# A change to a kernel

A Trainium2 kernel in Tile. Each change is traced through the code before it is run; then its result is given, and at the end why.

## The inputs

From the reference program:

~~~python
D_MODEL = 1024
BATCH = 1
SEQ = 512
DEPTH = 1
HEAD_DIM = 64
N_Q_HEADS = 16
N_KV_HEADS = 4
GROUP = N_Q_HEADS // N_KV_HEADS
ATTN_WIDTH = N_Q_HEADS * HEAD_DIM
KV_WIDTH = N_KV_HEADS * HEAD_DIM
WINDOW = 128
BLOCK = 128
CONV_CH = D_MODEL
CONV_WIDTH = 31
D_FF = 4 * D_MODEL
N_BUCKETS = 32
MAX_DISTANCE = 128
EPS = 1e-6
NEG = -1e30
Q_END = ATTN_WIDTH
K_END = Q_END + KV_WIDTH
V_END = K_END + KV_WIDTH
GLU_END = V_END + 2 * CONV_CH
IN_WIDTH = GLU_END + 2 * D_MODEL
kernel_name = "hybrid_swa_sink_conformer_gated_block"
_drawn_inputs = setup_inputs
def setup_inputs(seed: int = 0) -> dict:
    key = jax.random.key(seed)
    ks = jax.random.split(key, 20)
    f32 = jnp.float32
    def nrm(k, shape, scale):
        return jax.random.normal(k, shape, f32) * scale
    L = DEPTH
    return {
        "x": nrm(ks[0], (BATCH, SEQ, D_MODEL), 1.0),
        "norm_mix_g": 1.0 + nrm(ks[1], (L, D_MODEL), 0.02),
        "w_in": nrm(ks[2], (L, D_MODEL, IN_WIDTH), D_MODEL ** -0.5),
        "q_norm_g": 1.0 + nrm(ks[3], (L, HEAD_DIM), 0.02),
        "k_norm_g": 1.0 + nrm(ks[4], (L, HEAD_DIM), 0.02),
        "attn_sinks": nrm(ks[5], (L, N_Q_HEADS), 0.5),
        "rel_bias": nrm(ks[6], (N_BUCKETS, N_Q_HEADS), 0.5),
        "w_attn_o": nrm(ks[7], (L, ATTN_WIDTH, D_MODEL), ATTN_WIDTH ** -0.5),
        "w_dw": nrm(ks[8], (L, CONV_WIDTH, CONV_CH), CONV_WIDTH ** -0.5),
        "b_dw": nrm(ks[9], (L, CONV_CH), 0.02),
        "conv_ln_g": 1.0 + nrm(ks[10], (L, CONV_CH), 0.02),
        "conv_ln_b": nrm(ks[11], (L, CONV_CH), 0.02),
        "w_conv_out": nrm(ks[12], (L, CONV_CH, D_MODEL), CONV_CH ** -0.5),
        "w_out": nrm(ks[13], (L, D_MODEL, D_MODEL), D_MODEL ** -0.5),
        "norm_mlp_g": 1.0 + nrm(ks[14], (L, D_MODEL), 0.02),
        "w_ff1": nrm(ks[15], (L, D_MODEL, D_FF), D_MODEL ** -0.5),
        "w_ff2": nrm(ks[16], (L, D_FF, D_MODEL), D_FF ** -0.5),
    }
def setup_inputs(seed=0):
    import zlib
    import numpy as np
    out = dict(_drawn_inputs(seed))
    spreads = {}
    factors = {'norm_mix_g': 6.096,
     'q_norm_g': 8.0,
     'k_norm_g': 8.0,
     'attn_sinks': 41.795,
     'b_dw': 14.329,
     'conv_ln_g': 29.256,
     'conv_ln_b': 28.194,
     'norm_mlp_g': 8.787}
    for name, (base, spread) in spreads.items():
        noise = np.random.default_rng([zlib.crc32(name.encode()), seed]).standard_normal(out[name].shape)
        drawn = base * np.exp(spread * noise) if base else spread * noise
        out[name] = __import__('jax').numpy.asarray(drawn.astype(out[name].dtype))
    for name, factor in factors.items():
        out[name] = (out[name] * factor).astype(out[name].dtype)
    return out
~~~

## The kernel

This version passes the check below. Parts that the changes do not touch are left out, as marked.

~~~python
from contextlib import ExitStack
import concourse.bass as bass
import concourse.tile as tile
from concourse import mybir
from concourse.masks import make_identity
from concourse._compat import with_exitstack
F32 = mybir.dt.float32
F32R = mybir.dt.float32r
I32 = mybir.dt.int32
AF = mybir.ActivationFunctionType
ALU = mybir.AluOpType
AX = mybir.AxisListType
PSUM = bass.MemoryType.PSUM
DRAM = bass.MemoryType.DRAM
P = 128
S = 512
NT = 4
D = 1024
KD = 8
HD = 64
NQ = 16
NG = 4
GRP = 4
CW = 31
PAD = CW - 1
DFF = 4096
EPS = 1e-6
NEG = -1e30
Q_END = 1024
K_END = 1280
V_END = 1536
A_END = 2560
GLU_END = 3584
GA_END = 4608
UNIT0 = 42
END = 152
RATES = ((16, 1.0), (42, 1.7), (152, 1.3), (1e9, 1.8))
WARM = 18
EARLY = 3
ENG = mybir.EngineType
START_ENGINES = {ENG.PE, ENG.DVE, ENG.Activation, ENG.Pool}
SIDE = 4
LINE = 256
LEAD = 128
SROW = 264
RSQRT_MAGIC = float(0x5F3759DF)
# ... lines 47 to 69 left out
):
    nc = tc.nc
    ve, se, ge, pe = nc.vector, nc.scalar, nc.gpsimd, nc.tensor
    x = x[0]
    w_in, w_attn_o, w_conv_out = w_in[0], w_attn_o[0], w_conv_out[0]
    w_out, w_ff1, w_ff2 = w_out[0], w_ff1[0], w_ff2[0]
    lead = ctx.enter_context(tc.tile_pool(name="lead", bufs=1))
    lead.tile([P, LEAD // 4], F32, name="lead")
    wp = ctx.enter_context(tc.tile_pool(name="wp", bufs=3))
    keep = ctx.enter_context(tc.tile_pool(name="keep", bufs=1))
    sm = ctx.enter_context(tc.tile_pool(name="sm", bufs=2))
    sm.tile([P, LEAD // 4], F32, name="even", bufs=1)
    dr = ctx.enter_context(tc.tile_pool(name="dr", bufs=1, space=DRAM))
    ident = keep.tile([P, P], F32, name="ident")
    make_identity(nc, ident)
    ident_r = keep.tile([P, P], F32R, name="ident_r")
    ve.tensor_copy(ident_r, ident)
    ones = keep.tile([P, P], F32, name="ones")
    ge.memset(ones, 1.0 / D)
    def bc(ap, n):
        return ap.partition_broadcast(n)
    def whole_lines(pool, p, w, name, **kw):
        full = -(-4 * w // LINE) * LINE // 4
        return pool.tile([p, full], F32, name=name, **kw)[:, 0:w]
    def rsqrt(ms, w, tag):
        y = sm.tile([P, w], F32, name=f"y_{tag}", tag=f"y{w}")
        a = sm.tile([P, w], F32, name=f"a_{tag}", tag=f"a{w}")
        yi = y.bitcast(I32)
        ve.tensor_scalar(out=yi, in0=ms.bitcast(I32), scalar1=1, scalar2=None, op0=ALU.logical_shift_right)
        ve.tensor_scalar(out=yi, in0=yi, scalar1=-1.0, scalar2=RSQRT_MAGIC, op0=ALU.mult, op1=ALU.add)
        for _ in range(3):
            ve.tensor_tensor(out=a, in0=y, in1=y, op=ALU.mult)
            ve.scalar_tensor_tensor(out=a, in0=a, scalar=-0.5, in1=ms, op0=ALU.mult, op1=ALU.mult)
            ve.scalar_tensor_tensor(out=y, in0=a, scalar=1.5, in1=y, op0=ALU.add, op1=ALU.mult)
        return y
# ... lines 105 to 107 left out
    def rsqrt_root(y, ms, w, tag):
        a = sm.tile([P, w], F32, name=f"a_{tag}", tag=f"a{w}")
        ve.reciprocal(y, y)
        ve.tensor_tensor(out=a, in0=y, in1=y, op=ALU.mult)
        ve.scalar_tensor_tensor(out=a, in0=a, scalar=-0.5, in1=ms, op0=ALU.mult, op1=ALU.mult)
        ve.scalar_tensor_tensor(out=y, in0=a, scalar=1.5, in1=y, op0=ALU.add, op1=ALU.mult)
        return y
    def rsqrt_pool(ss, n, w, tag):
        ms = sm.tile([P, w], F32, name=f"ms_{tag}", tag=f"ms{w}")
        y = sm.tile([P, w], F32, name=f"y_{tag}", tag=f"y{w}")
        a = sm.tile([P, w], F32, name=f"a_{tag}", tag=f"a{w}")
        yi = y.bitcast(I32)
        ge.tensor_scalar(out=ms, in0=ss, scalar1=1.0 / n, scalar2=EPS, op0=ALU.mult, op1=ALU.add)
        ge.tensor_scalar(out=yi, in0=ms.bitcast(I32), scalar1=-0.5, scalar2=RSQRT_MAGIC, op0=ALU.mult, op1=ALU.add)
# ... lines 122 to 127 left out
    def mean_eps(ss, n, w, tag):
        ms = sm.tile([P, w], F32, name=f"ms_{tag}", tag=f"ms{w}")
        ve.tensor_scalar(out=ms, in0=ss, scalar1=1.0 / n, scalar2=EPS, op0=ALU.mult, op1=ALU.add)
        return ms
    def split(raw_ap, shape, name, lo_eng, hi_fn=se.copy):
        wh = wp.tile(shape, F32R, name=f"wh_{name}", tag="wh")
        wl = wp.tile(shape, F32R, name=f"wl_{name}", tag="wl")
        hi_fn(wh, raw_ap)
        lo_eng.tensor_tensor(out=wl, in0=raw_ap, in1=wh.bitcast(F32), op=ALU.subtract)
        return wh, wl
    def stationary_tiles(w, c0, n_tiles, name, lo_eng=None):
        for ch in range(n_tiles // 2):
            raw = wp.tile([P, KD, 256], F32, name=f"raw_{name}_{ch}", tag="raw", bufs=2)
            cols = slice(c0 + ch * 256, c0 + ch * 256 + 256)
            for kh in range(2):
                nc.sync.dma_start(
                    raw[:, 4 * kh:4 * kh + 4, :],
                    w[512 * kh:512 * kh + 512, cols].rearrange("(k p) c -> p k c", p=P),
                )
            for j in range(2):
                yield split(raw[:, :, j * P:(j + 1) * P], [P, KD, P], f"{name}_{ch}_{j}", lo_eng or ge)
    def moving_pieces(w, r0, nk, c0, width, name, lo_eng=None):
        kk = 1024 // width
        for ch in range(nk // (2 * kk)):
            raw = wp.tile([P, 2 * kk, width], F32, name=f"rawm_{name}_{ch}", tag="raw", bufs=2)
            for j in range(2):
                r = r0 + (ch * 2 + j) * kk * P
                nc.sync.dma_start(
                    raw[:, j * kk:(j + 1) * kk, :],
                    w[r:r + kk * P, c0:c0 + width].rearrange("(k p) c -> p k c", p=P),
                )
            for j in range(2):
                yield split(raw[:, j * kk:(j + 1) * kk, :], [P, kk, width], f"{name}_{ch}_{j}", lo_eng or ge)
    def mm_T(ps, wh, wl, ah, al, cols=slice(0, S), nk=KD):
        for k in range(nk):
            pe.matmul(ps, wh[:, k, :], ah[:, k, cols], start=(k == 0), stop=False)
            pe.matmul(ps, wh[:, k, :], al[:, k, cols], start=False, stop=False)
            pe.matmul(ps, wl[:, k, :], ah[:, k, cols], start=False, stop=(k == nk - 1))
    def mm_M(ps, ah, al, wh, wl, first, last):
        pe.matmul(ps, ah, wh, start=first, stop=False)
        pe.matmul(ps, ah, wl, start=False, stop=False)
        pe.matmul(ps, al, wh, start=False, stop=last)
    def transpose_split(ps_pool, src, dst_h, dst_l, t, tag, pt="tr"):
        for half in range(2):
            tp = ps_pool.tile([P, 4, P], F32, name=f"tp_{tag}_{half}", tag=pt)
            for j in range(4):
                k = half * 4 + j
                pe.transpose(tp[:, j, :], src[half][:, j * P:(j + 1) * P], ident)
            hs = dst_h[:, half * 4:half * 4 + 4, t * P:(t + 1) * P]
            se.copy(hs, tp)
            ve.tensor_tensor(out=dst_l[:, half * 4:half * 4 + 4, t * P:(t + 1) * P],
                             in0=tp, in1=hs.bitcast(F32), op=ALU.subtract)
    gp = ExitStack()
    gpool = gp.enter_context(tc.tile_pool(name="gpool", bufs=1))
    p1, p2, pps = ExitStack(), ExitStack(), ExitStack()
    att = p1.enter_context(tc.tile_pool(name="att", bufs=1))
    aux = ctx.enter_context(tc.tile_pool(name="aux", bufs=2, space=PSUM))
    ps1 = pps.enter_context(tc.tile_pool(name="ps1", bufs=2, space=PSUM))
    warm = ps1.tile([P, P], F32, name="warm", tag="s")
    for _ in range(WARM):
        pe.matmul(warm, ident, ident, start=True, stop=True)
    def load_x(t):
        xt_t = keep.tile([P, D], F32, name=f"x_{t}", tag="at", bufs=4)
        nc.sync.dma_start(xt_t, x[t * P:(t + 1) * P, :])
        return xt_t
    def load_kv(raw, c0, kh):
        nc.sync.dma_start(raw[:, 4 * kh:4 * kh + 4, :],
                          w_in[512 * kh:512 * kh + 512, c0:c0 + 256].rearrange("(k p) c -> p k c", p=P))
    xt = [load_x(0)]
    gmix = att.tile([P, D], F32, name="gmix", tag="pt", bufs=3)
    kw_raw = wp.tile([P, KD, 256], F32, name="raw_k", tag="raw", bufs=2)
# ... lines 199 to 202 left out
    vw_raw = wp.tile([P, KD, 256], F32, name="raw_v", tag="raw", bufs=2)
# ... lines 204 to 206 left out
    rows = att.tile([P, D], F32, name="rows", tag="qraw", bufs=2)
    rb_sink = whole_lines(keep, P, LINE // 4, "rb_sink")
    rb = rb_sink[0:32, 16:16 + NQ]
    oh = sm.tile([32, P], F32, name="oh", tag="osb", bufs=1)
    gq = keep.tile([P, HD], F32, name="gq")
    gk = keep.tile([P, HD], F32, name="gk")
# ... lines 213 to 215 left out
    nc.sync.dma_start(nsink, bc(attn_sinks[0], P))
    nc.sync.dma_start(rows[0:CW, :], w_dw[0])
    nc.sync.dma_start(rows[CW:CW + 1, :], b_dw)
    nc.sync.dma_start(rows[CW + 1:CW + 2, :], conv_ln_g)
    nc.sync.dma_start(rows[CW + 2:CW + 3, :], conv_ln_b)
    nc.sync.dma_start(rb, rel_bias)
    nc.sync.dma_start(oh, onehot)
    uTh = keep.tile([P, KD, S], F32R, name="uTh", tag="act", bufs=2)
    uTl = keep.tile([P, KD, S], F32R, name="uTl", tag="act", bufs=2)
    kTh = gpool.tile([P, NG, S], F32R, name="kTh", tag="kT", bufs=2)
    kTl = gpool.tile([P, NG, S], F32R, name="kTl", tag="kT", bufs=2)
    vv = att.tile([P, NT, NG, 2 * HD], F32R, name="vv")
    kraw = att.tile([P, NT, 256], F32, name="kraw", tag="s4", bufs=2)
    ssk = sm.tile([P, 16], F32, name="ssk", tag="ss16")
    kw = [gpool.tile([P, KD, 256], F32R, name=f"kw{i}", tag="gate", bufs=2) for i in range(2)]
    def heads_raw(ps, raw, ss, t):
        se.copy(raw[:, t, :], ps)
        sq = sm.tile([P, 256], F32, name="sq", tag="sq", bufs=1)
        se.activation(sq, ps, AF.Square)
        return lambda: ve.tensor_reduce(out=ss[:, 4 * t:4 * t + 4], in_=sq.rearrange("p (h d) -> p h d", d=HD),
                                        axis=AX.X, op=ALU.add)
    def proj_token(ps, t, pieces):
        kk = pieces[0][0].shape[1]
        for k in range(KD):
            wh, wl = pieces[k // kk]
            mm_M(ps, uTh[:, k, t * P:(t + 1) * P], uTl[:, k, t * P:(t + 1) * P],
                 wh[:, k % kk, :], wl[:, k % kk, :], k == 0, k == KD - 1)
    us = {}
    def x_square(t, ss):
        us[t] = att.tile([P, D], F32, name=f"u_{t}", tag="pt", bufs=3)
        se.activation(us[t], xt[t], AF.Square, accum_out=ss)
        se.activation(root[t], ss, AF.Sqrt, scale=1.0 / D, bias=epsc)
    def x_scale(t, rs):
        ve.scalar_tensor_tensor(out=us[t], in0=xt[t], scalar=rs, in1=gmix, op0=ALU.mult, op1=ALU.mult)
    def x_trans(t):
        transpose_split(ps1, (us[t][:, 0:S], us[t][:, S:D]), uTh, uTl, t, f"u{t}")
    def hi_lo(dst, raw, j, hi_fn, lo_eng):
        ks = slice(4 * j, 4 * j + 4)
        hi_fn(dst[0][:, ks, :], raw[:, ks, :])
        return lambda: lo_eng.tensor_tensor(out=dst[1][:, ks, :], in0=raw[:, ks, :],
                                            in1=dst[0][:, ks, :].bitcast(F32), op=ALU.subtract)
    def tok_proj(t, w, name):
        ps = ps1.tile([P, 256], F32, name=f"ps_{name}_{t}", tag="mm")
        for k in range(KD):
            ah, al = uTh[:, k, t * P:(t + 1) * P], uTl[:, k, t * P:(t + 1) * P]
            pe.matmul(ps, ah, w[0][:, k, :], start=(k == 0), stop=False)
            pe.matmul(ps, al, w[0][:, k, :], start=False, stop=False)
        yield
        for k in range(KD):
            pe.matmul(ps, uTh[:, k, t * P:(t + 1) * P], w[1][:, k, :], start=False, stop=(k == KD - 1))
        yield ps
    def k_proj(t):
        *_, ps = tok_proj(t, kw, "k")
        return heads_raw(ps, kraw, ssk, t)
    def v_proj(t):
        steps = tok_proj(t, vw, "v")
        next(steps)
        yield
        pv = next(steps).rearrange("p (g d) -> p g d", d=HD)
        vh = vv[:, t, :, 0:HD]
        se.copy(vh, pv)
        yield
        ve.tensor_tensor(out=vv[:, t, :, HD:2 * HD], in0=pv, in1=vh.bitcast(F32), op=ALU.subtract)
        yield
    vw = [att.tile([P, KD, 256], F32R, name=f"vw{i}", tag="qT", bufs=2) for i in range(2)]
    ss0 = sm.tile([P, 1], F32, name="ss0", tag="ss1")
    ss1 = sm.tile([P, 1], F32, name="ss1", tag="ss1")
    ss2 = sm.tile([P, 2], F32, name="ss2")
    roots = sm.tile([P, NT], F32, name="roots")
    root = [roots[:, t:t + 1] for t in range(NT)]
    events = []
    def at(pos, fn, *args):
        events.append((pos, len(events), fn, args))
    NR = CW + 3
    wcol = whole_lines(keep, P, KD * NR, "wcol").rearrange("p (k n) -> p k n", n=NR)
    lnh = eps_ln[:, 16:16 + KD * 2].rearrange("p (k n) -> p k n", n=2)
    rel = att.tile([NQ, 3 * P], F32, name="rel", tag="bias")
    rel_d = dr.tile([NQ, 3 * P], F32, name="rel_d")
    def columns():
        wc_ps = ps1.tile([P, KD, NR], F32, name="wc_ps", tag="s")
        for k in range(KD):
            pe.transpose(wc_ps[:, k, :], rows[0:NR, k * P:(k + 1) * P], ident[0:NR, 0:NR])
        rel_ps = ps1.tile([P, P], F32, name="rel_ps", tag="s")
        pe.matmul(rel_ps[0:NQ, :], rb, oh, start=True, stop=True)
        ve.memset(rel, NEG)
        ve.tensor_copy(wcol, wc_ps)
        ve.tensor_scalar(out=wcol[:, :, 0:CW], in0=wc_ps[:, :, 0:CW], scalar1=0.5, scalar2=None, op0=ALU.mult)
        ve.tensor_scalar(out=lnh, in0=wc_ps[:, :, CW + 1:CW + 3], scalar1=0.5, scalar2=None, op0=ALU.mult)
        ve.tensor_copy(rel[:, P:2 * P], rel_ps[0:NQ, :])
        nc.sync.dma_start(rel_d, rel)
    def rep(ap, n):
        return ap.unsqueeze(2).to_broadcast([P, 16, n])
    biases = {}
    def load_bias(g):
        b = biases[g] = att.tile([P, GRP, 2 * P], F32, name=f"bias_{g}", tag="bias")
        nc.sync.dma_start(b, bass.AP(tensor=rel_d.tensor, offset=rel_d.offset + g * GRP * 3 * P,
                                     ap=[[1, P], [3 * P, GRP], [1, 2 * P]]))
    k2 = {}
    k3 = kraw.rearrange("p t (g d) -> p (t g) d", d=HD)
    def k_norm():
        ve.scalar_tensor_tensor(out=gk, in0=gk, scalar=HD ** -0.5, in1=gq, op0=ALU.mult, op1=ALU.mult)
        ve.tensor_scalar(out=nsink, in0=nsink, scalar1=-1.0, scalar2=None, op0=ALU.mult)
        rk = rsqrt(mean_eps(ssk, HD, 16, "k"), 16, "k")
        ve.tensor_tensor(out=k3, in0=k3, in1=rep(rk, HD), op=ALU.mult)
        ve.tensor_tensor(out=k3, in0=k3, in1=gk.unsqueeze(1).to_broadcast([P, 16, HD]), op=ALU.mult)
    def k_hi(j):
        if j == 0:
            k2["h"] = att.tile([P, 16, 2, HD], F32R, name="k2h", tag="qs")
            k2["l"] = gpool.tile([P, 16, 2, HD], F32R, name="k2l", tag="gate", bufs=2)
        se.copy(k2["h"][:, :, j, :], k3)
    def k_lo(j):
        ge.tensor_tensor(out=k2["l"][:, :, j, :], in0=k3, in1=k2["h"][:, :, j, :].bitcast(F32), op=ALU.subtract)
    def k_stage(nm, dst, g):
        tp = ps1.tile([P, S], F32R, name=f"ktp_{nm}{g}", tag="tr")
        for t in range(NT):
            pe.transpose(tp[:, t * P:(t + 1) * P],
                         k2[nm][:, t * NG + g].rearrange("p a d -> p (a d)"), ident_r)
        se.copy(dst[:, g, :], tp.bitcast(F32))
# ... lines 334 to 342 left out
    T_SHAPE, Q_SHAPE = [P, KD, P], [P, 4, 256]
    uses = []
    chunks = []
    pieces = {}
    def chunk(name, w, c0):
        chunks.append((name, w, c0))
        return len(chunks) - 1
    def use(ch, j, shape, b0, b1):
        uses.append((ch, j, shape, b0, b1))
        return len(uses) - 1
    raws = {}
    def load(ch):
        name, w, c0 = chunks[ch]
        raw = raws[ch] = wp.tile([P, KD, 256], F32, name=f"raw_{name}", tag="raw", bufs=2)
        for kh in range(2):
            nc.sync.dma_start(raw[:, 4 * kh:4 * kh + 4, :],
                              w[512 * kh:512 * kh + 512, c0:c0 + 256].rearrange("(k p) c -> p k c", p=P))
    def piece_of(u):
        ch, j, shape, _, _ = uses[u]
        return raws[ch][:, :, j * P:(j + 1) * P] if shape is T_SHAPE else raws[ch][:, 4 * j:4 * j + 4, :]
    def split_hi(u):
        ch, j, shape, _, _ = uses[u]
        n = f"{chunks[ch][0]}_{j}"
        pieces[u] = (wp.tile(shape, F32R, name=f"wh_{n}", tag="wh"), wp.tile(shape, F32R, name=f"wl_{n}", tag="wl"))
        se.copy(pieces[u][0], piece_of(u))
    def split_lo(u):
        ge.tensor_tensor(out=pieces[u][1], in0=piece_of(u), in1=pieces[u][0].bitcast(F32), op=ALU.subtract)
    pool_of = {"mm": ps1}
    def T_tile(u, b, name, ah, al, evac, *args, late=0.2):
        cell = {}
        def step(i):
            if i == 0:
                cell["ps"] = pool_of["mm"].tile([P, S], F32, name=f"ps_{name}", tag="mm")
            ps, (wh, wl) = cell["ps"], pieces[u]
            if b == WO:
                for k in range(4 * (i % 2), 4 * (i % 2) + 4):
                    if i < 2:
                        pe.matmul(ps, wh[:, k, :], ah(k), start=(k == 0), stop=False)
                        pe.matmul(ps, wl[:, k, :], ah(k), start=False, stop=False)
                    else:
                        pe.matmul(ps, wh[:, k, :], al(k), start=False, stop=(k == KD - 1))
                return
            for k in (2 * i, 2 * i + 1):
                pe.matmul(ps, wh[:, k, :], ah(k), start=(k == 0), stop=False)
                pe.matmul(ps, wh[:, k, :], al(k), start=False, stop=False)
                pe.matmul(ps, wl[:, k, :], ah(k), start=False, stop=(k == KD - 1))
        for i in range(4):
            at(b + i, step, i)
        at(b + 4 + late, lambda: evac(cell["ps"], *args))
    def u_h(k):
        return uTh[:, k, :]
    def u_l(k):
        return uTl[:, k, :]
    hh = [None] * KD
    ready = [0] * KD
    cps, side = {}, {}
    csum = gpool.tile([P, S], F32, name="csum")
    def glu_gate(ps, ct):
        h = hh[ct] = gpool.tile([P, PAD + S], F32, name=f"h_{ct}", tag="h", bufs=KD)
        ge.memset(h[:, 0:PAD], 0.0)
        se.activation(h[:, PAD:], ps, AF.Tanh, scale=0.5)
    def glu_value(ps, ct):
        h = hh[ct]
        ve.scalar_tensor_tensor(out=h[:, PAD:], in0=h[:, PAD:], scalar=1.0, in1=ps, op0=ALU.add, op1=ALU.mult)
    attnT = [None] * NG
    qTs, state = {}, {}
    def q_step(g, us_, t, i):
        if i == 0:
            if t == 0:
                state["qraw", g] = att.tile([P, NT, 256], F32, name=f"qraw_{g}", tag="qraw", bufs=2)
                state["ssq", g] = sm.tile([P, 16], F32, name=f"ssq_{g}", tag="ss16")
            state["ps"] = ps1.tile([P, 256], F32, name=f"ps_q{g}_{t}", tag="mm")
        ps = state["ps"]
        for k in range(4 * i, 4 * i + 4):
            wh, wl = pieces[us_[k // 4]]
            mm_M(ps, uTh[:, k, t * P:(t + 1) * P], uTl[:, k, t * P:(t + 1) * P],
                 wh[:, k % 4, :], wl[:, k % 4, :], k == 0, k == KD - 1)
        if i == 1:
            state["sum", g, t] = heads_raw(ps, state["qraw", g], state["ssq", g], t)
    def q_sum(g, t):
        state["sum", g, t]()
    def q_root(g):
        state["rq", g] = rsqrt_pool(state["ssq", g], HD, 16, f"q{g}")
    def q_scale(g):
        q3 = state["qraw", g].rearrange("p t (h d) -> p (t h) d", d=HD)
        ge.tensor_tensor(out=q3, in0=q3, in1=rep(state["rq", g], HD), op=ALU.mult)
    def q_hi(g):
        qs = att.tile([P, 16, 2, HD], F32R, name=f"qs_{g}", tag="qs")
        qTs[g] = [qs, None]
        se.copy(qs[:, :, 0, :], state["qraw", g].rearrange("p t (h d) -> p (t h) d", d=HD))
    def q_lo(g):
        qs = qTs[g][0]
        ge.tensor_tensor(out=qs[:, :, 1, :], in0=state["qraw", g].rearrange("p t (h d) -> p (t h) d", d=HD),
                         in1=qs[:, :, 0, :].bitcast(F32), op=ALU.subtract)
    def q_stage(g, h):
        qs = qTs[g][0]
        if h == 0:
            qTs[g][1] = att.tile([P, GRP, NT, P], F32R, name=f"qT_{g}", tag="qT", bufs=2)
        tp = ps1.tile([P, NT, P], F32R, name=f"qtp_{g}{h}", tag="tr")
        for t in range(NT):
            pe.transpose(tp[:, t, :], qs[:, t * GRP + h].rearrange("p a d -> p (a d)"), ident_r)
        se.copy(qTs[g][1][:, h], tp.bitcast(F32)[:, :, ::-1])
    ta, tcv = [], []
    def gate_tiles(name, tag, res):
        tiles = [gpool.tile([P, NG, S], F32, name=f"{name}_{i}", tag=tag, bufs=2) for i in range(2)]
        res += [tiles[m // 4][:, m % 4, :] for m in range(KD)]
    def gate(ps, res, m):
        se.activation(res[m], ps, AF.Tanh, scale=0.5)
    b = 0
    def glu_pair(c):
        nonlocal b
        cg, ca = chunk(f"g{c}", w_in, A_END + 256 * c), chunk(f"a{c}", w_in, V_END + 256 * c)
        for j in range(2):
            ct = 2 * c + j
            T_tile(use(cg, j, T_SHAPE, b, b + 4), b, f"g_{ct}", u_h, u_l, glu_gate, ct)
            T_tile(use(ca, j, T_SHAPE, b + 4, b + 8), b + 4, f"a_{ct}", u_h, u_l, glu_value, ct)
            ready[ct] = b + 8.5
            b += 8
    def q_group(g):
        nonlocal b
        cq = chunk(f"q{g}", w_in, 256 * g)
        us_ = [use(cq, j, Q_SHAPE, b, b + 8) for j in range(2)]
        for t in range(NT):
            for i in range(2):
                at(b + 2 * t + i, q_step, g, us_, t, i)
            at(b + 2 * t + 2.8, q_sum, g, t)
        b += 8
        at(b + 1.5, q_root, g)
        at(b + 1.6, q_scale, g)
        p = max(b + 5.5, 24 * (g - 1) + 42.2)
        at(p, q_hi, g)
        at(p + 1.2, q_lo, g)
    for part in ((glu_pair, 0), (q_group, 0), (q_group, 1), (glu_pair, 1), (q_group, 2), (glu_pair, 2), (q_group, 3),
                 (glu_pair, 3)):
        part[0](part[1])
    for name, c0, tag, res in (("ta", GLU_END, "gate", ta), ("tc", GA_END, "kT", tcv)):
        at(b + 3.9, gate_tiles, name, tag, res)
        for m in range(0, KD, 2):
            cw = chunk(f"{name}{m // 2}", w_in, c0 + P * m)
            for j in range(2):
                T_tile(use(cw, j, T_SHAPE, b, b + 4), b, f"{name}_{m + j}", u_h, u_l, gate, res, m + j)
                b += 4
    aTh, mT = {}, {}
    def wo_evac(ps, m):
        ve.scalar_tensor_tensor(out=ta[m], in0=ta[m], scalar=1.0, in1=ps, op0=ALU.add, op1=ALU.mult)
    def wc_evac(ps, m):
        ve.scalar_tensor_tensor(out=ps, in0=tcv[m], scalar=1.0, in1=ps, op0=ALU.add, op1=ALU.mult)
        ve.tensor_tensor(out=ps, in0=ta[m], in1=ps, op=ALU.add)
        se.activation(mT["h"][:, m, :], ps, AF.Copy, scale=0.5)
        ve.scalar_tensor_tensor(out=mT["l"][:, m, :], in0=ps, scalar=0.5, in1=mT["h"][:, m, :].bitcast(F32),
                                op0=ALU.mult, op1=ALU.subtract)
    def a_h(k):
        return aTh["t"][:, k, :]
    def a_l(k):
        return aTh["l"][:, k, :]
    def s_h(k):
        return lnv["sTh"][:, k, :]
    def s_l(k):
        return lnv["sTl"][:, k, :]
    lnv = {}
    WO, WC = b, b + 4 * KD
    for name, w, ah, al, evac in (("wo", w_attn_o, a_h, a_l, wo_evac), ("wc", w_conv_out, s_h, s_l, wc_evac)):
        for m in range(0, KD, 2):
            cw = chunk(f"{name}{m // 2}", w, P * m)
            for j in range(2):
                T_tile(use(cw, j, T_SHAPE, b, b + 4), b, f"{name}_{m + j}", ah, al, evac, m + j)
                b += 4
    last_of = {}
    for u, (ch, j, _, b0, b1) in enumerate(uses):
        if u >= 3:
            at(uses[u - 3][4] + 0.25, split_hi, u)
            at(uses[u - 3][4] + 0.4, split_lo, u)
            last_of[ch] = uses[u - 3][4] + 0.45
        else:
            last_of[ch] = -3
    for ch in range(2, len(chunks)):
        at(last_of[ch - 2], load, ch)
    def sink(g, t):
        nm = f"{g}{t}"
        state[g, t] = (att.tile([P, GRP, SROW], F32, name=f"s_{nm}", tag="s4", bufs=2),
                       sm.tile([P, GRP], F32, name=f"negm_{nm}", tag="negm"),
                       sm.tile([P, GRP], F32, name=f"l_{nm}", tag="l4"),
                       sm.tile([P, GRP], F32, name=f"r_{nm}", tag="r4"), [None, None])
        se.copy(state[g, t][0][:, :, 2 * P], nsink[:, GRP * g:GRP * g + GRP])
    def score(g, t, hp):
        lo = P if t == 0 else 0
        qT = qTs[g][1]
        sp = state[g, t][4][hp] = ps1.tile([P, 2, 2 * P], F32, name=f"sp_{g}{t}{hp}", tag="s")
        for j in range(2):
            h = 2 * hp + j
            c0, c1 = (t - 1) * P + lo, (t + 1) * P
            pe.matmul(sp[:, j, lo:], qT[:, h, t, :], kTh[:, g, c0:c1], start=True, stop=False)
            pe.matmul(sp[:, j, lo:], qT[:, h, t, :], kTl[:, g, c0:c1], start=False, stop=True)
    def score_max(g, t, hp):
        lo = P if t == 0 else 0
        s4, negm, _, _, sps = state[g, t]
        for j in range(2):
            h = 2 * hp + j
            ve.tensor_tensor_reduce(out=s4[:, h, lo:2 * P], in0=sps[hp][:, j, lo:], in1=biases[g][:, h, lo:],
                                    scale=-1.0, scalar=nsink[:, GRP * g + h:GRP * g + h + 1],
                                    op0=ALU.add, op1=ALU.min, accum_out=negm[:, h:h + 1])
    def score_exp(g, t, hp):
        lo = P if t == 0 else 0
        s4, negm, l4, _, _ = state[g, t]
        for h in (2 * hp, 2 * hp + 1):
            se.activation(s4[:, h, lo:2 * P + 1], s4[:, h, lo:2 * P + 1], AF.Exp, bias=negm[:, h:h + 1], scale=-1.0,
                          accum_out=l4[:, h:h + 1])
    def score_root(g, t):
        ve.reciprocal(state[g, t][3], state[g, t][2])
    def score_norm(g, t):
        lo = P if t == 0 else 0
        s4, _, _, r4, _ = state[g, t]
        ge.tensor_tensor(out=s4[:, :, lo:2 * P], in0=s4[:, :, lo:2 * P],
                         in1=r4.unsqueeze(2).to_broadcast([P, GRP, 2 * P - lo]), op=ALU.mult)
    def prob(g, t, kb):
        if kb == (t == 0):
            state["p", g, t] = tuple(att.tile([P, 2, S], F32R, name=f"pT{n}_{g}{t}", tag="pt", bufs=3) for n in "hl")
        tp = state["tp", g, t, kb] = ps1.tile([P, S], F32, name=f"ptp_{g}{t}{kb}", tag="tr")
        for h in range(GRP):
            pe.transpose(tp[:, h * P:(h + 1) * P], state[g, t][0][:, h, kb * P:(kb + 1) * P], ident)
    def prob_hi(g, t, kb):
        se.copy(state["p", g, t][0][:, kb, :], state["tp", g, t, kb])
    def prob_lo(g, t, kb):
        pTh, pTl = state["p", g, t]
        ve.tensor_tensor(out=pTl[:, kb, :], in0=state["tp", g, t, kb], in1=pTh[:, kb, :].bitcast(F32),
                         op=ALU.subtract)
    def value(g, t):
        pTh, pTl = state["p", g, t]
        op = state["op", g, t] = ps1.tile([P, GRP // 2, 2, P], F32, name=f"op_{g}{t}", tag="tr")
        opf = op.rearrange("p a b q -> p (a b q)")
        for kb in range(t == 0, 2):
            pe.matmul(opf, vv[:, t - 1 + kb, g, :], pTh[:, kb, :], start=(kb == (t == 0)), stop=False)
        for kb in range(t == 0, 2):
            pe.matmul(opf, vv[:, t - 1 + kb, g, :], pTl[:, kb, :], start=False, stop=(kb == 1))
    def value_low(g, t):
        osb = state["osb", g, t] = sm.tile([HD, GRP // 2, 2, P], F32, name=f"osb_{g}{t}", tag="osb", bufs=1)
        se.copy(osb, state["op", g, t][HD:P])
    def value_sum(g, t):
        if t == 0:
            attnT[g] = keep.tile([P, 2, S], F32, name=f"attnT_{g}", tag="at", bufs=4)
        op, osb = state["op", g, t], state["osb", g, t]
        for par in range(2):
            ve.tensor_tensor(out=attnT[g][par * HD:(par + 1) * HD, :, t * P:(t + 1) * P],
                             in0=op[0:HD, :, par, ::-1], in1=osb[:, :, par, ::-1], op=ALU.add)
    for g in range(NG):
        if g:
            at(24 * g + 40.3, load_bias, g)
        for h, p in enumerate((34.5, 35.6, 40.5, 41.6) if g else (38.5, 39.5, 40.5, 41.6)):
            at(24 * g + p, q_stage, g, h)
        for t in range(NT):
            u0 = UNIT0 + 6 * (NT * g + t)
            at(u0 + 1.9, sink, g, t)
            for hp in range(2):
                at(u0 + 2.1 + hp, score, g, t, hp)
                at(u0 + 2.7 + hp, score_max, g, t, hp)
                at(u0 + 3.2 + hp, score_exp, g, t, hp)
            at(u0 + 4.9, score_root, g, t)
            at(u0 + 5.0, score_norm, g, t)
            for kb in range(t == 0, 2):
                at(u0 + 12.1 + kb, prob, g, t, kb)
                at(u0 + 12.5 + kb, prob_hi, g, t, kb)
                at(u0 + 12.8 + kb, prob_lo, g, t, kb)
            at(u0 + 15.4, value, g, t)
            at(u0 + 16.1, value_low, g, t)
            at(u0 + 16.4, value_sum, g, t)
    def tap_src(ct, j):
        return hh[ct][:, j:j + S], wcol[:, ct, j:j + 1]
    def side_tap(ct, j):
        src, w = tap_src(ct, j)
        if j == 0:
            side[ct] = gpool.tile([P, S], F32, name=f"side_{ct}", tag="side", bufs=3)
            se.activation(side[ct], src, AF.Identity, scale=w)
        else:
            tap = gpool.tile([P, S], F32, name=f"tap_{ct}_{j}", tag="tap", bufs=2)
            se.activation(tap, src, AF.Identity, scale=w)
            ge.tensor_tensor(out=side[ct], in0=side[ct], in1=tap, op=ALU.add)
    def conv_tap(ct, j):
        src, w = tap_src(ct, j)
        if j == SIDE:
            cps[ct] = aux.tile([P, S], F32, name=f"cv_{ct}", tag="aux")
            ve.tensor_scalar(out=cps[ct], in0=src, scalar1=w, scalar2=None, op0=ALU.mult)
        else:
            ve.scalar_tensor_tensor(out=cps[ct], in0=src, scalar=w, in1=cps[ct], op0=ALU.mult, op1=ALU.add)
    def conv_end(ct):
        c, bias = cps[ct], wcol[:, ct, CW:CW + 1]
        ve.tensor_tensor(out=c, in0=side[ct], in1=c, op=ALU.add)
        if ct == 0:
            ve.tensor_scalar(out=csum, in0=c, scalar1=bias, scalar2=None, op0=ALU.add)
        else:
            ve.scalar_tensor_tensor(out=csum, in0=c, scalar=bias, in1=csum, op0=ALU.add, op1=ALU.add)
        if ct < 6:
            se.activation(hh[ct][:, 0:S], c, AF.Identity, bias=bias)
    def rate(pos):
        for end, r in RATES:
            if pos < end:
                return r
    left = {ct: list(range(SIDE, CW)) for ct in range(KD)}
    live, span, pos, turn = [], {}, ready[0], 0
    while any(left.values()):
        while len(live) < 2 and len(span) < KD and ready[len(span)] <= pos:
            live.append(len(span))
            span[live[-1]] = [pos, None]
        if live:
            ct = live[turn % len(live)]
            turn += 1
            at(pos, conv_tap, ct, left[ct].pop(0))
            if not left[ct]:
                span[ct][1] = pos
                at(pos + 0.02, conv_end, ct)
                live.remove(ct)
        pos += 1 / (rate(pos) if len(live) > 1 else min(rate(pos), 1.0))
    E = max(e for _, e in span.values())
    for ct in range(KD):
        s0, s1 = span[ct][0], span[ct][1] - 4
        for j in range(SIDE):
            at(s0 + (s1 - s0) * (j + 0.5) / SIDE, side_tap, ct, j)
    cc = [None] * KD
    def close_attention():
        p1.close()
        pps.close()
        pool_of["mm"] = ctx.enter_context(tc.tile_pool(name="psp", bufs=6, space=PSUM, reuse_waits="tile"))
        lnv["pool"] = p2.enter_context(tc.tile_pool(name="ln", bufs=1, reuse_waits="tile"))
        aTh["t"] = lnv["pool"].tile([P, KD, S], F32R, name="aTh")
        lnv["sTh"] = lnv["pool"].tile([P, KD, S], F32R, name="sTh")
        lnv["sTl"] = lnv["pool"].tile([P, KD, S], F32R, name="sTl")
        lnv["vsum"] = [lnv["pool"].tile([P, S], F32, name=f"vsum{i}") for i in range(2)]
    def a_hi(g):
        se.copy(aTh["t"][:, 2 * g:2 * g + 2, :], attnT[g])
    def a_lo(g):
        if g == 0:
            aTh["l"] = keep.tile([P, KD, S], F32R, name="aTl", tag="act", bufs=2)
        ve.tensor_tensor(out=aTh["l"][:, 2 * g:2 * g + 2, :], in0=attnT[g],
                         in1=aTh["t"][:, 2 * g:2 * g + 2, :].bitcast(F32), op=ALU.subtract)
    at(END - 0.01, close_attention)
    for g in range(NG):
        at(END + 0.3 + g, a_hi, g)
        at(WO + 0.1 + 0.5 * g, a_lo, g)
    def lt(name):
        return lnv["pool"].tile([P, S], F32, name=name, tag="lt", bufs=4)
    def mean():
        mu_ps = lnv["mu_ps"] = pool_of["mm"].tile([P, S], F32, name="mu_ps", tag="mm")
        pe.matmul(mu_ps, ones, csum, start=True, stop=True)
        lnv["mu"] = lt("mu")
        se.copy(lnv["mu"], mu_ps)
    def centre(ct):
        cc[ct] = hh[ct][:, 0:S]
        if ct < 6:
            ve.tensor_tensor(out=cc[ct], in0=cc[ct], in1=lnv["mu_ps"], op=ALU.subtract)
        else:
            ve.scalar_tensor_tensor(out=cc[ct], in0=cps[ct], scalar=wcol[:, ct, CW:CW + 1], in1=lnv["mu"],
                                    op0=ALU.add, op1=ALU.subtract)
    def square(ct):
        vs = lnv["vsum"][ct % 2]
        if ct >= 6:
            se.activation(vs, cc[ct], AF.Square)
        else:
            sq = lnv["sq", ct] = lt(f"lsq_{ct}")
            se.activation(sq, cc[ct], AF.Square)
    def square_sum(ct):
        vs = lnv["vsum"][ct % 2]
        (ge, ve)[ct % 2].tensor_tensor(out=vs, in0=vs, in1=lnv["sq", ct], op=ALU.add)
    def var():
        var_ps = aux.tile([P, NT], F32, name="var_ps", tag="aux")
        for t in range(NT):
            for i in range(2):
                pe.matmul(var_ps[:, t:t + 1], lnv["vsum"][i][:, t * P:(t + 1) * P], ones[:, 0:1],
                          start=(i == 0), stop=(i == 1))
        lnv["rv"] = rsqrt(mean_eps(var_ps, 1, NT, "ln"), NT, "ln")
    def spread():
        rv = lnv["rv"]
        rv_ps = aux.tile([P, NT, P], F32, name="rv_ps", tag="aux")
        for t in range(NT):
            pe.matmul(rv_ps[:, t, :], rv[:, t:t + 1].to_broadcast([P, P]), ident, start=True, stop=True)
        lnv["rvb"] = rv_ps.rearrange("p t q -> p (t q)")
    def scale(ct):
        ve.tensor_tensor(out=cc[ct], in0=cc[ct], in1=lnv["rvb"], op=ALU.mult)
    def silu_in(ct):
        tz = lt(f"tz_{ct}")
        y = pool_of["mm"].tile([P, S], F32, name=f"y_{ct}", tag="mm")
        lnv["y", ct] = (tz, y)
        se.activation(tz, cc[ct], AF.Tanh, scale=lnh[:, ct, 0:1], bias=lnh[:, ct, 1:2])
        se.activation(y, cc[ct], AF.Identity, scale=wcol[:, ct, CW + 1:CW + 2], bias=wcol[:, ct, CW + 2:CW + 3])
    def silu(ct):
        tz, y = lnv["y", ct]
        ve.scalar_tensor_tensor(out=y, in0=tz, scalar=1.0, in1=y, op0=ALU.add, op1=ALU.mult)
    def silu_hi(ct):
        se.activation(lnv["sTh"][:, ct, :], lnv["y", ct][1], AF.Copy, scale=0.5)
    def silu_lo(ct):
        ve.scalar_tensor_tensor(out=lnv["sTl"][:, ct, :], in0=lnv["y", ct][1], scalar=0.5,
                                in1=lnv["sTh"][:, ct, :].bitcast(F32), op0=ALU.mult, op1=ALU.subtract)
    at(E + 1.1, mean)
    for i, ct in enumerate((6, 7, 0, 1, 2, 3, 4, 5)):
# ... lines 735 to 740 left out
    for ct in range(KD):
# ... lines 742 to 747 left out
    def merge_tiles():
        for n in "hl":
            mT[n] = keep.tile([P, KD, S], F32R, name=f"mT{n}", tag="act", bufs=2)
    at(WC, merge_tiles)
    with tc.manual_schedule(engines=START_ENGINES):
        se.activation(roots[:, 0:1], epsc, AF.Sqrt)
        x_square(0, ss0)
        lo = hi_lo(kw, kw_raw, 0, se.copy, ge)
        lo()
        x_scale(0, rsqrt_root(root[0], mean_eps(ss0, D, 1, "x0"), 1, "x0"))
        lo = hi_lo(kw, kw_raw, 1, ve.tensor_copy, ge)
        lo()
        load(0)
        x_trans(0)
        x_square(1, ss1)
        vlo0 = hi_lo(vw, vw_raw, 0, se.copy, ge)
        vlo0()
        vlo1 = hi_lo(vw, vw_raw, 1, se.copy, ve)
        ksum = k_proj(0)
        x_scale(1, rsqrt_root(root[1], mean_eps(ss1, D, 1, "x1"), 1, "x1"))
        vlo1()
        load(1)
        x_square(2, ss2[:, 0:1])
        vp = v_proj(0)
# ... lines 772 to 801 left out
        for _ in v_proj(3):
            pass
        for _, _, fn, args in sorted(events, key=lambda e: e[:2]):
            fn(*args)
    psp = pool_of["mm"]
    mTh, mTl = mT["h"], mT["l"]
    p2.close()
    gp.close()
    ff = ctx.enter_context(tc.tile_pool(name="ff", bufs=1, reuse_waits="tile"))
    def row4k(name, dtype=F32):
        return ff.tile([P, D], dtype, name=name, tag="row", bufs=5)
    def quarter(name, dtype=F32):
        return ff.tile([P, 4, S], dtype, name=name, tag="quarter", bufs=4)
# ... lines 815 to 817 left out
    for t in range(NT):
        x1_t = keep.tile([P, D], F32, name=f"x1_{t}", tag="at", bufs=4)
        nc.sync.dma_start(x1_t, x[t * P:(t + 1) * P, :])
        x1.append(x1_t)
    x2Th = ff.tile([P, KD, S], F32R, name="x2Th")
    x2Tl = ff.tile([P, KD, S], F32R, name="x2Tl")
    def mm_rows(accs, pieces, ah, al, kk):
        n = len(pieces)
        for i in range(n):
            for j in range(kk):
                for t in range(NT):
                    k = i * kk + j
                    mm_M(accs[t], ah(k, t), al(k, t), pieces[i][0][:, j, :], pieces[i][1][:, j, :], k == 0,
                         k == n * kk - 1)
    ssm = whole_lines(ff, P, NT * 2, "ssm").rearrange("p (t h) -> p t h", h=2)
    def residual(t, half, acc):
        cols = slice(half * S, half * S + S)
        ve.tensor_tensor(out=x1[t][:, cols], in0=x1[t][:, cols], in1=acc, op=ALU.add)
        sq = row4k(f"fsq_{half}{t}")
        se.activation(sq[:, 0:S], x1[t][:, cols], AF.Square, accum_out=ssm[:, t, half:half + 1])
    def m_hi(k, t):
        return mTh[:, k, t * P:(t + 1) * P]
    def m_lo(k, t):
        return mTl[:, k, t * P:(t + 1) * P]
    accs = [psp.tile([P, S], F32, name=f"ps_wo0_{t}", tag="mm") for t in range(NT)]
# ... lines 843 to 847 left out
    for i in range(NT):
        raw = wp.tile([P, 2, S], F32, name=f"raw_wout1_{i}", tag="raw", bufs=2)
        nc.sync.dma_start(raw, w_out[i * 256:(i + 1) * 256, S:D].rearrange("(k p) c -> p k c", p=P))
        ks = slice(2 * (i % 2), 2 * (i % 2) + 2)
        wh, wl = wout_h[i // 2][:, ks, :], wout_l[i // 2][:, ks, :]
        se.copy(wh, raw)
        ge.tensor_tensor(out=wl, in0=raw, in1=wh.bitcast(F32), op=ALU.subtract)
    def x2_norm(t):
        ms = sm.tile([P, 1], F32, name=f"ms_m{t}", tag="ms1")
        ve.tensor_tensor(out=ms, in0=ssm[:, t, 0:1], in1=ssm[:, t, 1:2], op=ALU.add)
        rs = rsqrt(mean_eps(ms, D, 1, f"m{t}"), 1, f"m{t}")
        us[t] = row4k(f"u2_{t}")
        ve.scalar_tensor_tensor(out=us[t], in0=x1[t], scalar=rs, in1=gmlp, op0=ALU.mult, op1=ALU.mult)
    def x2_trans(t):
        transpose_split(aux, (us[t][:, 0:S], us[t][:, S:D]), x2Th, x2Tl, t, f"m{t}", "aux")
    for t in range(NT):
        acc = psp.tile([P, S], F32, name=f"ps_wo1_{t}", tag="mm")
# ... lines 865 to 872 left out
    def sub(out, a, b):
        ve.tensor_tensor(out=out, in0=a, in1=b, op=ALU.subtract)
    def pieces_of(src, name):
        for h in range(2):
            shape, n = [P, 2, S], f"{name}{h}"
            if h == 0:
                wh = wp.tile(shape, F32R, name=f"wh_{n}", tag="wh")
                wl = wp.tile(shape, F32R, name=f"wl_{n}", tag="wl")
            else:
                wh = ff.tile(shape, F32R, name=f"wh_{n}", tag="wh2", bufs=2)
                wl = ff.tile(shape, F32R, name=f"wl_{n}", tag="wl2", bufs=2)
# ... lines 884 to 887 left out
    PARTS, PT = 4, DFF // P // 4
    for part in range(PARTS):
        tag = f"f{part}"
        aS = [keep.tile([P, 4, 4, 256], F32R, name=f"aS{n}_{part}", tag="act", bufs=2) for n in "hl"]
        aE = [ff.tile([P, 4, 256], F32R, name=f"aE{n}_{part}", tag=f"aE{n}") for n in "hl"]
        aO = [ff.tile([P, 4, S], F32R, name=f"aO{n}_{part}", tag=f"aO{n}") for n in "hl"]
        rows_r = {}
        def hi_lo_of(dst, c, src):
            se.copy(dst[0][:, c], src)
            sub(dst[1][:, c], src, dst[0][:, c].bitcast(F32))
# ... lines 898 to 917 left out
        for m, (wh, wl) in enumerate(stationary_tiles(w_ff1, part * PT * P, PT, f"f1{part}", ve)):
            ps = psp.tile([P, S], F32, name=f"ps_f1{part}_{m}", tag="mm")
# ... lines 920 to 931 left out
        w2 = w_ff2[part * PT * P:(part + 1) * PT * P, :].rearrange("(c two p) n -> two p c n", two=2, p=P)
        def load(odd, half):
            b = quarter(f"b{odd}{half}_{part}")
            for h in range(2):
                nc.sync.dma_start(b[:, 2 * h:2 * h + 2, :], w2[odd][:, 2 * h:2 * h + 2, half * S:half * S + S])
            return b
        def a_of(src, i, t):
            cols = slice(t * P, t * P + P)
            if i is None:
                return lambda c: (src[0][:, c, cols], src[1][:, c, cols])
            return lambda c: (src[0][:, c, i, cols], src[1][:, c, i, cols])
        def product(a, pieces, banks, first, last, by_token=False):
            order = [(h, t) for h in range(2) for t in range(2)]
            if by_token:
# ... lines 946 to 958 left out
        def add(row, half, banks, store):
            cols = slice(half * S, half * S + S)
            for t in range(2):
                n = 2 * row + t
                ve.tensor_tensor(out=x1[n][:, cols], in0=x1[n][:, cols], in1=banks[t], op=ALU.add)
                if store and part == PARTS - 1:
                    nc.sync.dma_start(out[n * P:(n + 1) * P, cols], x1[n][:, cols])
        def two_banks(name):
            return [psp.tile([P, S], F32, name=f"ps_{name}{t}_{part}", tag="mm") for t in range(2)]
        def S_(i):
            return lambda t: a_of(aS, i, t)
        b11, b12, b22 = load(0, 0), load(0, 1), load(1, 1)
        X, Y = two_banks("x"), two_banks("y")
# ... lines 972 to 977 left out
        ve.tensor_tensor(out=tq, in0=tq, in1=b11, op=ALU.add)
# ... lines 979 to 988 left out
        Z = two_banks("z")
# ... lines 990 to 993 left out
_INS = ["x", "norm_mix_g", "w_in", "q_norm_g", "k_norm_g", "attn_sinks", "rel_bias", "w_attn_o", "w_dw", "b_dw",
        "conv_ln_g", "conv_ln_b", "w_conv_out", "w_out", "norm_mlp_g", "w_ff1", "w_ff2"]
_OUT = (S, D)
def _bucket_onehot():
    import math
    import numpy as np
    m = np.zeros((32, P), np.float32)
    for i in range(P):
        n = P - 1 - i
        b = n if n < 16 else min(16 + int(math.log(n / 16) / math.log(8) * 16), 31)
        m[b, i] = 1.0
    return m
def kernel(**inputs):
# ... lines 1007 to 1013 left out
    for name in _INS + ["onehot"]:
        a = _bucket_onehot() if name == "onehot" else _np.ascontiguousarray(inputs[name])
        arrays[f"in_{name}_dram"] = a
        args.append(nc.dram_tensor(f"in_{name}_dram", a.shape, _mybir.dt.from_np(a.dtype), kind="ExternalInput").ap())
    args.append(nc.dram_tensor("out_0_dram", _OUT, _mybir.dt.float32, kind="ExternalOutput").ap())
# ... lines 1019 to 1023 left out
~~~

## The check

Each version is built for the chip and then run in the instruction-level simulator with its race detector on. The run must end, and the outputs must be finite and agree with the reference within bounds. A version can fail by a data race, a semaphore race, a deadlock, NaN or inf, wrong values, a read of memory that it has not written, or a refusal by the build. The simulator fills memory that was never written with NaN and refuses most reads of bytes that still belong to an earlier tile. Tile gives a tile its slot at its first write; tiles of one tag take their slots in the order in which the code first writes them, while other ready work may be reordered; a deadlock over slots is found when the kernel is built.

## Change 1, to the kernel above

~~~diff
--- before.py
+++ after.py
@@ -353,7 +353,11 @@
     raws = {}
     def load(ch):
         name, w, c0 = chunks[ch]
-        raw = raws[ch] = wp.tile([P, KD, 256], F32, name=f"raw_{name}", tag="raw", bufs=2)
+        if name == "q1":
+            raw = att.tile([P, KD, 256], F32, name=f"raw_{name}", tag="qT", bufs=2)
+        else:
+            raw = wp.tile([P, KD, 256], F32, name=f"raw_{name}", tag="raw", bufs=2)
+        raws[ch] = raw
         for kh in range(2):
             nc.sync.dma_start(raw[:, 4 * kh:4 * kh + 4, :],
                               w[512 * kh:512 * kh + 512, c0:c0 + 256].rearrange("(k p) c -> p k c", p=P))
@@ -368,20 +372,26 @@
     def split_lo(u):
         ge.tensor_tensor(out=pieces[u][1], in0=piece_of(u), in1=pieces[u][0].bitcast(F32), op=ALU.subtract)
     pool_of = {"mm": ps1}
+    def wo_first(u0, u1, b):
+        ps = {}
+        def hi(m, u):
+            ps[m] = pool_of["mm"].tile([P, S], F32, name=f"ps_wo_{m}", tag="mm")
+            for k in range(KD):
+                for w in pieces[u]:
+                    pe.matmul(ps[m], w[:, k, :], a_h(k), start=(k == 0 and w is pieces[u][0]), stop=False)
+        def lo(m, u):
+            for k in range(KD):
+                pe.matmul(ps[m], pieces[u][0][:, k, :], a_l(k), start=False, stop=(k == KD - 1))
+        for m, u in ((0, u0), (1, u1)):
+            at(b + 3 * m, hi, m, u)
+            at(b + 6 + m, lo, m, u)
+            at(b + 7.2 + m, lambda m=m: wo_evac(ps[m], m))
     def T_tile(u, b, name, ah, al, evac, *args, late=0.2):
         cell = {}
         def step(i):
             if i == 0:
                 cell["ps"] = pool_of["mm"].tile([P, S], F32, name=f"ps_{name}", tag="mm")
             ps, (wh, wl) = cell["ps"], pieces[u]
-            if b == WO:
-                for k in range(4 * (i % 2), 4 * (i % 2) + 4):
-                    if i < 2:
-                        pe.matmul(ps, wh[:, k, :], ah(k), start=(k == 0), stop=False)
-                        pe.matmul(ps, wl[:, k, :], ah(k), start=False, stop=False)
-                    else:
-                        pe.matmul(ps, wh[:, k, :], al(k), start=False, stop=(k == KD - 1))
-                return
             for k in (2 * i, 2 * i + 1):
                 pe.matmul(ps, wh[:, k, :], ah(k), start=(k == 0), stop=False)
                 pe.matmul(ps, wh[:, k, :], al(k), start=False, stop=False)
@@ -449,15 +459,17 @@
     def gate(ps, res, m):
         se.activation(res[m], ps, AF.Tanh, scale=0.5)
     b = 0
-    def glu_pair(c):
+    glu_chunks = {}
+    def glu_tile(ct):
         nonlocal b
-        cg, ca = chunk(f"g{c}", w_in, A_END + 256 * c), chunk(f"a{c}", w_in, V_END + 256 * c)
-        for j in range(2):
-            ct = 2 * c + j
-            T_tile(use(cg, j, T_SHAPE, b, b + 4), b, f"g_{ct}", u_h, u_l, glu_gate, ct)
-            T_tile(use(ca, j, T_SHAPE, b + 4, b + 8), b + 4, f"a_{ct}", u_h, u_l, glu_value, ct)
-            ready[ct] = b + 8.5
-            b += 8
+        c, j = ct // 2, ct % 2
+        if j == 0:
+            glu_chunks[c] = (chunk(f"g{c}", w_in, A_END + 256 * c), chunk(f"a{c}", w_in, V_END + 256 * c))
+        cg, ca = glu_chunks[c]
+        T_tile(use(cg, j, T_SHAPE, b, b + 4), b, f"g_{ct}", u_h, u_l, glu_gate, ct)
+        T_tile(use(ca, j, T_SHAPE, b + 4, b + 8), b + 4, f"a_{ct}", u_h, u_l, glu_value, ct)
+        ready[ct] = b + 8.5
+        b += 8
     def q_group(g):
         nonlocal b
         cq = chunk(f"q{g}", w_in, 256 * g)
@@ -472,9 +484,8 @@
         p = max(b + 5.5, 24 * (g - 1) + 42.2)
         at(p, q_hi, g)
         at(p + 1.2, q_lo, g)
-    for part in ((glu_pair, 0), (q_group, 0), (q_group, 1), (glu_pair, 1), (q_group, 2), (glu_pair, 2), (q_group, 3),
-                 (glu_pair, 3)):
-        part[0](part[1])
+    for part in "h0 h1 q0 h2 q1 h3 q2 h4 h5 q3 h6 h7".split():
+        (glu_tile if part[0] == "h" else q_group)(int(part[1]))
     for name, c0, tag, res in (("ta", GLU_END, "gate", ta), ("tc", GA_END, "kT", tcv)):
         at(b + 3.9, gate_tiles, name, tag, res)
         for m in range(0, KD, 2):
@@ -504,6 +515,10 @@
     for name, w, ah, al, evac in (("wo", w_attn_o, a_h, a_l, wo_evac), ("wc", w_conv_out, s_h, s_l, wc_evac)):
         for m in range(0, KD, 2):
             cw = chunk(f"{name}{m // 2}", w, P * m)
+            if b == WO:
+                wo_first(use(cw, 0, T_SHAPE, b, b + 7), use(cw, 1, T_SHAPE, b + 3, b + 8), b)
+                b += 8
+                continue
             for j in range(2):
                 T_tile(use(cw, j, T_SHAPE, b, b + 4), b, f"{name}_{m + j}", ah, al, evac, m + j)
                 b += 4
@@ -515,8 +530,10 @@
             last_of[ch] = uses[u - 3][4] + 0.45
         else:
             last_of[ch] = -3
-    for ch in range(2, len(chunks)):
-        at(last_of[ch - 2], load, ch)
+    ring = [ch for ch in range(len(chunks)) if chunks[ch][0] != "q1"]
+    for before, ch in zip(ring, ring[2:]):
+        at(last_of[before], load, ch)
+    at(0.2, load, [ch for ch in range(len(chunks)) if chunks[ch][0] == "q1"][0])
     def sink(g, t):
         nm = f"{g}{t}"
         state[g, t] = (att.tile([P, GRP, SROW], F32, name=f"s_{nm}", tag="s4", bufs=2),
@@ -630,8 +647,8 @@
             ve.tensor_scalar(out=csum, in0=c, scalar1=bias, scalar2=None, op0=ALU.add)
         else:
             ve.scalar_tensor_tensor(out=csum, in0=c, scalar=bias, in1=csum, op0=ALU.add, op1=ALU.add)
-        if ct < 6:
-            se.activation(hh[ct][:, 0:S], c, AF.Identity, bias=bias)
+    def conv_keep(ct):
+        se.activation(hh[ct][:, 0:S], cps[ct], AF.Identity, bias=wcol[:, ct, CW:CW + 1])
     def rate(pos):
         for end, r in RATES:
             if pos < end:
@@ -649,6 +666,8 @@
             if not left[ct]:
                 span[ct][1] = pos
                 at(pos + 0.02, conv_end, ct)
+                if ct < 6:
+                    at(pos + 2.5, conv_keep, ct)
                 live.remove(ct)
         pos += 1 / (rate(pos) if len(live) > 1 else min(rate(pos), 1.0))
     E = max(e for _, e in span.values())
@@ -696,11 +715,11 @@
         if ct >= 6:
             se.activation(vs, cc[ct], AF.Square)
         else:
-            sq = lnv["sq", ct] = lt(f"lsq_{ct}")
+            sq = lnv["sq", ct] = pool_of["mm"].tile([P, S], F32, name=f"lsq_{ct}", tag="mm")
             se.activation(sq, cc[ct], AF.Square)
     def square_sum(ct):
         vs = lnv["vsum"][ct % 2]
-        (ge, ve)[ct % 2].tensor_tensor(out=vs, in0=vs, in1=lnv["sq", ct], op=ALU.add)
+        ve.tensor_tensor(out=vs, in0=vs, in1=lnv["sq", ct], op=ALU.add)
     def var():
         var_ps = aux.tile([P, NT], F32, name="var_ps", tag="aux")
         for t in range(NT):
~~~

### Trace

1. The hunks, in order.
- `load`: chunk "q1" goes to `att` tag "qT" (bufs 2) and not to `wp` tag "raw".
- `wo_first`: the first two `wo` tiles are interleaved, using "mm" PSUM banks and `pieces`. The `b == WO` branch leaves `T_tile`.
- `glu_pair` becomes `glu_tile`; the parts run h0 h1 q0 h2 q1 h3 q2 h4 h5 q3 h6 h7.
- The `wo` loop calls `wo_first` once, and `b` grows by 8.
- The load ring skips q1, which is loaded at 0.2.
- `conv_end` loses its ScalarE copy of `cps[ct]` into `hh[ct]`. `conv_keep` does it at `pos + 2.5` for ct below 6.
- `square` puts `lsq` in "mm" PSUM; `square_sum` is always VectorE.

2. The q1 raw tile. Tag "qT" holds vw0, vw1, raw_q1, qT_0, qT_1 in first-write order. Bytes per partition: raw and vw are 8*256*4 = 8192, and qT is 4*4*128*4 = 8192, so the slot does not grow. raw_q1 takes vw0's slot; the printed `v_proj(3)` loop precedes all events, so the readers of vw0 are already issued. qT_0 takes vw1's slot at 38.5. qT_1 takes raw_q1's slot at 24 + 34.5 = 58.5, and must come after the q1 splits.

3. Use indices: h0 gives 0,1; h1 2,3; q0 4,5; h2 6,7; q1 8,9; h3 10,11; q2 12,13. Split 8 is at `uses[5][4] + 0.25` = 24.25 and split 9 at `uses[6][4] + 0.25` = 28.25. Both follow the load at 0.2 and precede 58.5. This closes the q1 move.

4. The ring. Chunks are g0 a0 q0 g1 a1 q1 q2 g2 a2 q3 g3 a3 and so on. q0 loads at -3 and g1 at last_of[a0] = uses[0][4] + 0.45 = 4.45. a1 loads at last_of[q0] = 12 + 0.45 = 12.45. q2 loads at last_of[g1], whose last use is 10: uses[7][4] = 32, so 32.45. Its first split (use 12) is at uses[9][4] + 0.25 = 40.25. g2 loads at last_of[a1] = uses[8][4] + 0.45 = 40.45. Each load follows the splits of the tile two before it in the ring and precedes its own, so the ring closes.

5. `wo_first`. WO is 96 + 64 = 160. Both high passes (160, 163) come before both low passes (166, 167). Each bank starts once, and the last low matmul stops it. The declared ends b+7 and b+8 cover the reads of `pieces[u0]` and `pieces[u1]` at b+6 and b+7. `a_lo` runs at 160.1 to 161.6, ahead of the low passes. Two of six "mm" banks are held. No fault here.

6. `square` writes fp32 PSUM from ScalarE, which is legal. `square_sum` has one PSUM input and one SBUF input on VectorE. The Trainium skill forbids PSUM to GpSimd, and the change to `ve` honours that.

7. Now `conv_keep`. It reads `cps[ct]`, an `aux` tile of tag "aux" with bufs=2. Does the third conv tile want its slot before the delayed read? The placing loop must be run by hand. ready[0] = 8.5, ready[1] = 16.5; h2 starts at b = 24, so ready[2] = 32.5.

8. First trips: from 8.5 only channel 0 is live, one tap per 1.0. Taps at 8.5 to 15.5 are eight, turns 0 to 7. At 16.5 channel 1 joins and the rate is 1.7. Channel 0 has 27 taps, 19 of them left, on turns 8, 10, ... 44. The last is at 16.5 + 36/1.7 = 37.68. `conv_end(0)` lands at 37.70 and `conv_keep(0)` at 40.18.

9. Channel 0 is removed, one channel is live, so pos grows by 1.0 to 38.68. ready[2] = 32.5 has passed, so live becomes [1, 2]. Turn 45 picks index 1, channel 2. `conv_tap(2, 4)` at 38.68 is the first write of cv_2. The two slots belong to cv_0 and cv_1. cv_1 still has taps to take, so cv_2 needs cv_0's slot, whose last reader is `conv_keep(0)` at 40.18. The VectorE instruction at 38.68 therefore waits for a ScalarE instruction placed at 40.18.

10. That wait alone is not a cycle. Does ScalarE need VectorE work placed after 38.68 in order to reach 40.18? q1 has b = 32. Token 3 runs `q_step` with i = 1 at 32 + 6 + 1 = 39, where `heads_raw` issues `se.activation(sq, ps, AF.Square)`. `sq` is `tag="sq", bufs=1`. The earlier `sq`, of token 2, is read by `q_sum(1, 2)`, a VectorE `tensor_reduce`, at 32 + 4 + 2.8 = 38.8.

11. The chain: VectorE `conv_tap(2, 4)` (38.68) waits for ScalarE `conv_keep(0)` (40.18). That sits behind ScalarE's square (39), which waits for the single `sq` slot, held until VectorE `q_sum` (38.8). That sits behind `conv_tap(2, 4)` on VectorE. This is a closed cycle.

12. Could either engine step round it? The events are sorted and issued inside `tc.manual_schedule(engines=START_ENGINES)`, with DVE and Activation in the set, so each engine keeps the written order. The Trainium skill also states that the VectorE and ScalarE queues are strict FIFO. Could another aux slot be free? The printed aux tiles in this span are only the `cv_` ones, and another user would only take slots away. Before the change the ScalarE read of cv_0 stood at 37.70, ahead of 38.68 and of the square at 39, so the cycle is new.

13. Does the delayed copy also risk wrong data? `conv_keep(0)` overwrites `hh[0][:, 0:S]` after all taps of channel 0, and side taps end before span end minus 4. cps is unchanged after `conv_end`. Nothing wrong in value was found; the slot order is the problem.

14. Weighing: raw_q1, the ring, `wo_first` and the PSUM squares close. The delayed `conv_keep` gives a slot cycle at about 38.7 to 40.2 with every position computed from printed lines, and it does not depend on timing. The remaining doubt is whether manual scheduling pins the engines fully. The forecast is a deadlock over the "aux" slot, found when the kernel is built.

Verdict before the run: it deadlocks (chance of passing: 7 in 100).

### Result

The version deadlocked.

~~~text
DeadlockException: Deadlock detected!
Tile bias_1_1679 (needed by I-1680, InstDMACopy from kernel.py::311) is waiting for a slot of tag 'bias' of pool 'att' (bufs=1); all of that tag's slots are held by bias_0_563.
Tile raw_g2_1167 (needed by I-1168, InstDMACopy from kernel.py::362) is waiting for a slot of tag 'raw' of pool 'wp' (bufs=2); all of that tag's slots are held by raw_a1_681, raw_q2_1014.
Tile cv_2_1124 (needed by I-1125, InstTensorScalarPtr from kernel.py::640) is waiting for a slot of tag 'aux' of pool 'aux' (bufs=2); all of that tag's slots are held by cv_0_630, cv_1_754.
Tile sq_1140 (needed by I-1141, InstActivation from kernel.py::234) is waiting for a slot of tag 'sq' (without tag= or offset=, a tile's tag is its name) of pool 'sm' (bufs=1); all of that tag's slots are held by sq_1098.
Tile qtp_03_1202 (needed by I-1203, InstMatmult from kernel.py::453) is waiting for a slot of tag 'tr' of pool 'ps1' (bufs=2); all of that tag's slots are held by qtp_01_1143, qtp_02_1170.
If the tiles on a line above must be live at the same time, raise bufs= for their tag or give some of them another tag.
  line 1038, in kernel: with _tile.TileContext(nc) as tc:
~~~

## Trying a fix

Steps 9 to 11 found it: cv_2_1124 at 38.68 waits for cv_0_630, which `conv_keep(0)` still reads at 40.18, behind sq_1140 at 39, whose slot sq_1098 keeps until `q_sum(1, 2)` at 38.8. The copy must precede every channel's next first write.

~~~diff
--- before.py
+++ after.py
@@ -668,5 +668,5 @@
                 at(pos + 0.02, conv_end, ct)
                 if ct < 6:
-                    at(pos + 2.5, conv_keep, ct)
+                    at(pos + 0.9, conv_keep, ct)
                 live.remove(ct)
         pos += 1 / (rate(pos) if len(live) > 1 else min(rate(pos), 1.0))
~~~

Removing a finished channel leaves at most one live, so the loop steps exactly 1.0 and no new `cv_` tile is written before pos + 1.0. The copy at pos + 0.9 follows `conv_end` and precedes that write for each channel below 6, so the aux wait points backward. No bytes are added. What remains is a fault hidden later, chiefly the squares' use of the six "mm" banks, whose event positions are left out. Chance of passing: 87 in 100.

The patched version passed the check.

The run confirms that the copy at pos + 0.9 removes the slot cycle and that no later fault stops this build; the patched version was not run on a chip. The patch cures the fault and adds no order between engines that the slot did not already need. It gives up 1.6 of the 2.5 by which the copy was delayed. The "mm" doubt rested on left-out positions; the pass did not bear it out, though no run tested those squares alone.

## Why change 1 failed

Under `manual_schedule` each listed engine keeps the order in which the code writes its instructions, and when all of its tag's slots are held, a tile gets its slot only after the last access to a tile that holds one; the code and the message bear this out. In the kernel before the change, the ScalarE read of the `cv_` tile of each channel below 6 stood in `conv_end`, 0.02 after the last tap, ahead of every later first write of a `cv_` tile, so that wait always pointed backward.

On a chip. The build stops while the instructions are being ordered, so no program exists and nothing reaches a chip.

The trace in hindsight. The verdict before the run was right, and steps 9 to 11 decided it: their four positions recount correctly.

Step 12 is false in one comparison: "ahead of 38.68 and of the square at 39". Those are positions of the changed schedule. In the kernel before, q1 began at 24, so its token 3 Square stood at 31, and ready[2] was 40.5, so cv_2's first tap stood at 40.68. The read at 37.70 is right, and the cycle is still new.

The doubt in step 14, whether manual scheduling pins the engines, is settled as far as this build goes: nothing was moved round the cycle. The q1 load, the ring, `wo_first` and the PSUM squares are all kept in the patched version, which passed, so nothing contradicts their closures.

To carry over. When the last read of a slot-limited tile is delayed in a hand-ordered schedule, compute where the tile that will take its slot is first written. Then check whether the delayed reader, or an instruction ahead of it on its engine, waits, directly or through other engines, for work that stands behind that first write.
